# A change to a kernel

A Trainium2 kernel in raw Bass. Each change is traced through the code before it is run; then its result is given, and at the end why.

## The inputs

From the reference program:

~~~python
D_MODEL = 1024
BATCH = 1
SEQ = 128
DEPTH = 1
DEC_BATCH = 1
DEC_SEQ = 1024
PAST_LEN = 128
GRID_W = 64
GLA_HEADS = 4
GLA_KEY = D_MODEL // 2
GLA_VAL = D_MODEL
GLA_DK = GLA_KEY // GLA_HEADS
GLA_DV = GLA_VAL // GLA_HEADS
GATE_RANK = 16
GLA_TAU = 16.0
GLA_CHUNK = 64
S5_WIDTH = D_MODEL
S5_GROUP = 16
S5_GROUPS = S5_WIDTH // S5_GROUP
S5_STATE = 64
S5_CHUNK = 128
LRU_WIDTH = 3 * D_MODEL // 2
LRU_BLOCK = 128
LRU_BLOCKS = LRU_WIDTH // LRU_BLOCK
LRU_CONV = 4
LRU_C = 8.0
MLP_HIDDEN = 4 * D_MODEL
ALPHA = (2.0 * DEPTH) ** 0.25
BETA = (8.0 * DEPTH) ** -0.25
IN_WIDTHS = (GLA_KEY, GLA_KEY, GLA_VAL, GLA_VAL, 2 * GATE_RANK, S5_WIDTH, LRU_WIDTH, LRU_WIDTH, 3 * D_MODEL)
IN_COLS = sum(IN_WIDTHS)
kernel_name = "hybrid_gla_s5_rglru_flow_step"
F32 = jnp.float32
~~~

The reference program's inputs, by name, type and shape:

~~~text
x_prompt: float32 [1, 128, 1024]
x_sample: float32 [1, 1024, 1024]
state_gla: float32 [1, 1, 2, 4, 128, 256]
state_s5_re: float32 [1, 1, 2, 64, 64]
state_s5_im: float32 [1, 1, 2, 64, 64]
state_lru: float32 [1, 1, 2, 1536]
c: float32 [1, 1024]
c_ctx: float32 [1024]
w_ada: float32 [1, 1024, 6144]
b_ada: float32 [1, 6144]
w_in: float32 [1, 1024, 10272]
gla_w_gate: float32 [1, 2, 16, 512]
gla_b_gate: float32 [1, 2, 512]
gla_norm_g: float32 [1, 1024]
s5_lam_re: float32 [1, 2, 64, 64]
s5_lam_im: float32 [1, 2, 64, 64]
s5_log_step: float32 [1, 2, 64]
s5_b_re: float32 [1, 64, 64, 16]
s5_b_im: float32 [1, 64, 64, 16]
s5_c_re: float32 [1, 64, 16, 64]
s5_c_im: float32 [1, 64, 16, 64]
s5_d: float32 [1, 1024]
s5_w_glu: float32 [1, 1024, 1024]
lru_conv_w: float32 [1, 4, 1536]
lru_conv_b: float32 [1, 1536]
lru_w_a: float32 [1, 2, 12, 128, 128]
lru_b_a: float32 [1, 2, 1536]
lru_w_i: float32 [1, 2, 12, 128, 128]
lru_b_i: float32 [1, 2, 1536]
lru_lam: float32 [1, 2, 1536]
w_br_gla: float32 [1, 1024, 1024]
w_br_s5: float32 [1, 1024, 1024]
w_br_lru: float32 [1, 1536, 1024]
w_out: float32 [1, 1024, 1024]
ln1_g: float32 [1, 1024]
ln1_b: float32 [1, 1024]
ln2_g: float32 [1, 1024]
ln2_b: float32 [1, 1024]
w_mlp_in: float32 [1, 1024, 4096]
w_mlp_out: float32 [1, 4096, 1024]
~~~

## The kernel

This version passes the check below. Parts that the changes do not touch are left out, as marked.

~~~python
from contextlib import ExitStack
import numpy as np
import concourse.bass as bass
from concourse import mybir
F32 = mybir.dt.float32
F32R = mybir.dt.float32r
I32 = mybir.dt.int32
ALU = mybir.AluOpType
ACT = mybir.ActivationFunctionType
P = 128
D = 1024
KD = D // P
TC = 128
TS = 1024
T = TC + TS
NB = 3
# ... lines 17 to 21 left out
HEADS = 4
DK = 128
# ... lines 24 to 26 left out
GCH = 64
# ... lines 28 to 38 left out
GROUPS = 64
S5P = 64
S5I = 16
SCH = 8
NCH = T // SCH
# ... lines 44 to 48 left out
UW = 1024
PROJ0 = 7
AHEAD = 3
# ... lines 52 to 57 stand in the diff
(PC_W, PC_B, PC_BA, PC_BI, PC_C, PC_H0, PC_NEG, PC_NEG2) = (0, 4, 5, 7, 9, 11, 13, 15)
NPC = 17
class Chain:
    def __init__(self, eng, sem, i=0, per=0):
        self.eng, self.sem, self.base, self.per, self.n = eng, sem, i * per, per, 0
    def mark(self, ins):
        ins.then_inc(self.sem, 1)
        self.n += 1
    def sync(self):
        self.eng.wait_ge(self.sem, self.base + self.n)
    def __call__(self, ins):
        self.mark(ins)
        self.sync()
    def end(self):
        assert self.n == self.per, (self.n, self.per)
def move(dve, out, in_):
    return dve.tensor_scalar(out, in_, 1.0, None, ALU.mult)
def grid_table(pos_r, pos_c, k):
    if k < KD // 2:
        return pos_r[:, k, :].unsqueeze(2).to_broadcast([P, ROWS, GRID_W])
    return pos_c[:, k - KD // 2, :].unsqueeze(1).to_broadcast([P, ROWS, GRID_W])
def rev(ap):
# ... lines 80 to 95 stand in the diff
        self.zero = ctx.enter_context(nc.sbuf_tensor("zero", [P, 1], F32))[:, 0:1]
        self.psum = ctx.enter_context(nc.psum_tensor("bank", [P, 8 * 512], F32))
        self.bank = [self.psum[:, i * 512:(i + 1) * 512] for i in range(8)]
        self.stage, self.sems = 1, []
    def weight_buffers(self, ctx):
        self.raw, self.hi, self.lo = ([ctx.enter_context(self.nc.sbuf_tensor(f"w{self.stage}_{part}{s}", [P, UW], dt)) for s in range(2)]
                                      for part, dt in (("raw", F32), ("hi", F32R), ("lo", F32R)))
    def sem(self, name):
        self.sems.append(self.nc.alloc_semaphore(name=f"stage{self.stage}_{name}"))
        return self.sems[-1]
# ... lines 106 to 109 left out
def low_parts(pool, lo, raw, hi):
    for x in range(0, UW, UW // 4):
        part = slice(x, x + UW // 4)
        ins = pool.tensor_tensor(lo[:, part], raw[:, part], hi[:, part].bitcast(F32), ALU.subtract)
    return ins
class Stream:
    def __init__(self, core, name):
        self.core = core
        self.raw, self.hi, self.lo = [r[:] for r in core.raw], core.hi, core.lo
        self.raw_in = [core.sem(f"{name}_raw_in{s}") for s in range(2)]
        self.hi_done = core.sem(f"{name}_hi_done")
        self.split_done = core.sem(f"{name}_split_done")
        self.proj_done = core.sem(f"{name}_proj_done")
        self.bank_free = [core.sem(f"{name}_bank_free{s}") for s in range(2)]
# ... lines 124 to 131 left out
    def split(self, pool, u, par, q, groups_before, width=UW, used=None):
# ... lines 133 to 141 left out
        pool.tensor_tensor(self.lo[par][:, w], self.raw[par][:, w], self.hi[par][:, w].bitcast(F32),
                           ALU.subtract).then_inc(self.split_done, 1)
# ... lines 144 to 148 left out
    def split_lo(self, pool, u, par):
        pool.wait_ge(self.hi_done, u + 1)
        low_parts(pool, self.lo[par], self.raw[par], self.hi[par]).then_inc(self.split_done, 1)
    def project(self, pe, u, par, q, rhi, rlo, set_=None, nk=KD, k0=0, wait_split=True, start=True, stop=True,
# ... lines 153 to 156 left out
        for b in range(NB):
            if start:
                sem, base = free or (self.bank_free[set_], 3 * q)
                pe.wait_ge(sem, base + b + 1)
# ... lines 161 to 168 left out
def modulate_and_lru(core, hhi, hlo, mod, lctx, gctx):
    nc, dram = core.nc, core.dram
    with ExitStack() as ctx:
        ctx.callback(core.end_stage)
        def sb(name, shape, dt=F32):
            return ctx.enter_context(nc.sbuf_tensor(name, shape, dt))
        def sem(name):
            return core.sem(name)
        NSR, NSC = 4, 5
        S = Stream(core, "lru")
        with ExitStack() as early:
            def tmp_sb(name, shape):
                return early.enter_context(nc.sbuf_tensor(name, shape, F32))
            x = tmp_sb("x", [P, KD, T])
            pos_r = tmp_sb("pos_r", [P, KD // 2, ROWS])
            pos_c = tmp_sb("pos_c", [P, KD // 2, GRID_W])
            crow = tmp_sb("crow", [P, 2, D])
            prod = tmp_sb("prod", [P, D])
            dot = tmp_sb("dot", [P, NROW, 2])
# ... lines 188 to 195 stand in the diff
        xc_hi = sb("xc_hi", [P, T], F32R)
        xc_lo = sb("xc_lo", [P, T], F32R)
        rt = [sb(f"rt{d}", [P, T]) for d in range(2)]
# ... lines 199 to 237 left out
        with nc.Block() as block:
            @block.sync
            def _(sync):
# ... lines 241 to 300 left out
                for i in range(LBLK):
# ... lines 302 to 306 left out
                    if i == 2:
                        sync.dma_start(pre.wgate[0:64], dram["gla_wgate"]).then_inc(gla_small, 16)
                        sync.dma_start(pre.params[:], dram["gla_params"]).then_inc(gla_small, 16)
# ... lines 310 to 409 left out
            def _(act):
# ... lines 411 to 459 left out
                def decays(i):
# ... lines 461 to 463 left out
                    for d in range(2):
                        act.activation(at[d][:], rt[d][:], ACT.Exp, scale=params[:, i, PC_NEG + d:PC_NEG + d + 1])
                        act.activation(ht[d][:], rt[d][:], ACT.Exp,
                                       scale=params[:, i, PC_NEG2 + d:PC_NEG2 + d + 1]).then_inc(act_s, 1)
                    for d in range(2):
                        act.wait_ge(act_s, 2 * i + d + 1)
                        act.activation(rt[d][:], rt[d][:], ACT.Tanh,
                                       scale=params[:, i, PC_C + d:PC_C + d + 1]).then_inc(tanh_done, 1)
# ... lines 472 to 487 left out
                lam = params[:, :, PC_C:PC_C + 2]
# ... lines 489 to 538 left out
                for b in range(NB):
                    act.wait_ge(gla_mm, NB + b + 1)
                    act.activation(pre.q[:, b * BW:(b + 1) * BW], core.bank[AHEAD_BANK[NB + b]][:, 0:BW], ACT.Copy,
                                   scale=DK ** -0.5).then_inc(q_done, 1)
# ... lines 543 to 545 left out
            def _(dve):
                st = Chain(dve, dve_s)
                def coefficients():
                    dve.wait_ge(z_done, 2)
                    lam = params[:, :, PC_C:PC_C + 2]
# ... lines 551 to 577 left out
                def low_part(i):
                    dve.wait_ge(xh_done, i + 1)
                    dve.tensor_tensor(xc_lo[:, 0:TC], xc[i % 2][:, 0:TC], xc_hi[:, 0:TC].bitcast(F32), ALU.subtract)
                    dve.tensor_tensor(xc_lo[:, TC:T], xc[i % 2][:, XCS:XCS + TS], xc_hi[:, TC:T].bitcast(F32),
                                      ALU.subtract).then_inc(xl_done, 1)
# ... lines 583 to 611 left out
                def modulation():
# ... lines 613 to 632 left out
                    for n in range(NB * KD + 1):
                        if n < NB * KD:
# ... lines 635 to 637 left out
                            lo, hi = b * BW, (b + 1) * BW
# ... lines 639 to 643 left out
                        if n:
# ... lines 645 to 647 left out
                            dve.tensor_tensor(hlo[:, k, cols], h[(n - 1) % 4][:], hhi[:, k, cols].bitcast(F32),
                                              ALU.subtract).then_inc(lo_done, 1)
# ... lines 650 to 670 left out
                dve.scalar_tensor_tensor(pre.qd[:], pre.qd[:], 0.0, pre.ki[:], ALU.min, ALU.subtract).then_inc(forgot, 1)
                dve.wait_ge(forgot, 1)
                st(dve.tensor_tensor_scan(pre.ki[:], pre.run[:], pre.qd[:], 0.0, ALU.mult, ALU.add))
                half = pre.ki[:].rearrange("p (n x) -> p n x", x=P)[:, :, 0:GCH]
# ... lines 675 to 682 stand in the diff
        def sb(name, shape, dt=F32):
            return ctx.enter_context(nc.sbuf_tensor(name, shape, dt))
        def sem(name):
            return core.sem(name)
# ... lines 687 to 692 stand in the diff
        ki = [pre.ki, sb("ki1", [P, T])]
        mids = [pre.mids, sb("mids1", [P, NPAIR])]
        first = [sb(f"first{d}", [P, NPAIR]) for d in range(2)]
# ... lines 696 to 711 left out
        scale = sb("gla_scale", [P, BW])
        eps = sb("gla_eps", [P, 1])
        rr = [sb(f"rr{s}", [P, BW]) for s in range(2)]
        (small_in, state_in, band_mm, band_free, item_mm, free_act, free_dve, act_s, dve_s, ln_done, cum_done, ec_done, ke_done,
         k_free, gated, sc_mm, st_done, o_mm, o_done, sq_done, vs_done, rs_done, gm_done, rm_done, final_done, const_done) = (
            sem(n) for n in (
# ... lines 718 to 724 stand in the diff
        STEPS = [(0, n) for n in range(NPAIR)] + [(1, 0)] + [(1, n) for n in range(NPAIR - 1, 0, -1)]
        PIECES = ((0, 1, 2), (0, 2, 1))
        LAST = HEADS - 1
        FREED_AT = {n: s for s, (d, n) in enumerate(STEPS) if d}
        VALUES = [list(range(NPAIR))] + [[0, 8, 7, 6, 5, 4, 1, 2, 3]] * LAST
# ... lines 730 to 791 left out
        ITEM, FREED, AT_STEP = {}, [], {}
# ... lines 793 to 837 left out
        with nc.Block() as block:
            @block.sync
            def _(sync):
# ... lines 841 to 846 left out
                sync.sem_inc(item_mm, NB)
# ... lines 848 to 853 left out
                def load_cached(h):
                    if h:
                        sync.wait_ge(st_done, NSTEP * (h - 1) + NPAIR + 1)
                    for d in range(2):
                        sync.dma_start(cached[d][:], dram["state_gla"][HEADS * d + h]).then_inc(state_in, 16)
                def store_final(h, d):
                    sync.wait_ge(final_done, 2 * h + d + 1)
                    sync.dma_start(dram["new_gla"][HEADS * d + h], final[d][:]).then_inc(final_out[d], 16)
# ... lines 862 to 871 left out
                for e in range(2):
                    half = slice(e * S5P, (e + 1) * S5P)
                    sync.dma_start(lam[half, 2, :], dram["s5_step"][e].partition_broadcast(S5P)).then_inc(lam_in, 16)
                    for x in range(2):
                        sync.dma_start(lam[half, x, :], dram["s5_lam"][x, half]).then_inc(lam_in, 16)
# ... lines 877 to 891 left out
                for j in range(2 * NB):
                    store_y(LAST, j)
                for b in range(NB):
# ... lines 895 to 901 stand in the diff
                pool.memset(ones[:], 1.0 / DV).then_inc(const_done, 1)
                pool.memset(eps[:], 1e-5).then_inc(const_done, 1)
# ... lines 904 to 910 left out
            def _(pe):
# ... lines 912 to 924 left out
                def item(key):
# ... lines 926 to 955 left out
                    mm.then_inc(item_mm, 1)
                def scores(h, s):
# ... lines 958 to 964 left out
                    if d == 0:
                        pe.wait_ge(free_dve, value_freed(h, n))
                        if n % 3 == 0:
                            pe.wait_ge(free_act, FREED[ITEM["key", h, 0, PIECES[0].index(n // 3)]][1])
                    elif n == 0 or n % 3 == 2:
                        pe.wait_ge(free_act, FREED[ITEM["key", h, 1, PIECES[1].index(n // 3)]][1])
# ... lines 971 to 1007 left out
                for b in range(U_AHEAD):
# ... lines 1009 to 1014 left out
                    mm.then_inc(u_mm, 1)
# ... lines 1016 to 1018 left out
            def _(act):
# ... lines 1020 to 1025 left out
                def evac_band(n):
# ... lines 1027 to 1040 left out
                    elif h == LAST:
                        act.wait_ge(o_mm, NSTEP * LAST + NPAIR)
# ... lines 1043 to 1049 left out
                def evac_item(key):
# ... lines 1051 to 1054 left out
                    act.wait_ge(item_mm, ITEM[key] + 1)
# ... lines 1056 to 1066 left out
                    else:
# ... lines 1068 to 1071 left out
                        act.activation(scale[:], scale[:], ACT.Exp, scale=-0.5).then_inc(rs_done, 1)
                        return
                    ins.then_inc(free_act, 1)
                def log_gates(h, d):
                    act.wait_ge(free_act, FREED[ITEM["gate", h, d, NB - 1]][1])
# ... lines 1077 to 1079 left out
                def decays(h, d):
# ... lines 1081 to 1083 left out
                    act.activation(ki[d][:], ki[d][:], ACT.Exp, scale=-1.0 / GLA_TAU).then_inc(ec_done, 1)
                def square(h, b):
                    y = norm_band(b)
                    act.wait_ge(o_done, NSTEP * h + FREED_AT[max(NB * y, 1)] + 1)
                    if NB * h + b >= 2:
                        hb, bb = divmod(NB * h + b - 2, NB)
                        act.wait_ge(item_mm, ITEM["var", hb, 0, bb] + 1)
# ... lines 1091 to 1099 left out
                for h in range(HEADS):
                    for s in range(NSTEP):
# ... lines 1102 to 1113 left out
                        if h < LAST:
                            if s == 10:
                                log_gates(h + 1, 0)
                            if s == 13:
# ... lines 1118 to 1129 stand in the diff
                def accumulate(h, d):
                    a, c = qd[d][:], ki[d][:]
                    if d:
                        a, c = rev(a), rev(c)
                    st(dve.tensor_tensor_scan(c, run[:], a, 0.0, ALU.mult, ALU.add))
                    half = ki[d][:].rearrange("p (n x) -> p n x", x=P)[:, :, d * GCH:(d + 1) * GCH]
                    st(dve.tensor_copy(mids[d][:], half[:, :, 0 if d else GCH - 1]))
                    dve.tensor_tensor(half, half, mids[d][:].unsqueeze(2).to_broadcast([P, NPAIR, GCH]),
                                      ALU.subtract).then_inc(cum_done, 1)
# ... lines 1139 to 1150 left out
                def ended(h, d, x):
                    m = NB * (2 * h + d) + x
                    if m >= 2:
                        g, y = divmod(m - 2, NB)
                        dve.wait_ge(item_mm, ITEM["key", g // 2, g % 2, y] + 1)
# ... lines 1156 to 1163 left out
                def value(h, x):
# ... lines 1165 to 1167 left out
                    dve.wait_ge(item_mm, ITEM[key] + 1)
# ... lines 1169 to 1242 left out
                for h in range(HEADS):
                    for s in range(NSTEP):
# ... lines 1245 to 1283 left out
                        else:
                            if s in (14, 17):
                                spread(h, (s - 14) // 3)
                            if s == 16:
                                normalise(h, 0)
# ... lines 1289 to 1294 stand in the diff
                resonate(LAST, 2)
                resonate(LAST, 3)
                normalise(LAST, 2)
                resonate(LAST, 4)
                resonate(LAST, 5)
G4 = 4
# ... lines 1301 to 1307 stand in the diff
        def sb(name, shape, dt=F32):
            return ctx.enter_context(nc.sbuf_tensor(name, shape, dt))
        def sem(name):
            return core.sem(name)
# ... lines 1312 to 1317 left out
        LAST = NBT
        RESET = (NCC, NCS)
        S = Stream(core, "s5")
        S.raw, S.hi, S.lo = S.raw[::-1], S.hi[::-1], S.lo[::-1]
        pww = [sb(f"pww{c}", [P, GROUPS, SCH]) for c in "ri"]
        pq = [sb(f"pq{c}", [P, GROUPS, LAGS]) for c in "ri"]
        bb = [sb(f"bb{c}", [P, GROUPS, S5I]) for c in "ri"]
        cc = [sb(f"cc{c}", [P, GROUPS, S5I]) for c in "ri"]
# ... lines 1326 to 1329 left out
        mask = sb("mask", [P, NCH])
        ident = sb("s5_ident", [P, P])
        gate = [sb(f"gate{s}", [P, T]) for s in range(2)]
        up = [g[:].rearrange("p (s c) -> p s c", s=SCH) for g in gate]
# ... lines 1334 to 1342 stand in the diff
            blk = tmp_sb("blk", [P, P // S5I])
            blkt = tmp_sb("blkt", [P, P // S5I, S5I // 2])
            lagt = [tmp_sb(f"lagt{n}", [P, 4 * P]) for n in range(2)]
            lag0 = tmp_sb("lag0", [P, GROUPS * S5I // P, S5I])
            skip = tmp_sb("skip", [P, GROUPS * S5I // P, S5I])
            mul = tmp_sb("mul", [P, 8, 2, GROUPS])
# ... lines 1349 to 1351 left out
        wt = [sb(f"wt{c}", [P, G4 * P]) for c in "ri"]
        wtmp = sb("wtmp", [P, G4 * P])
        win = sb("win", [P, 2 * G4, P])
        HN = NCH + 2
        def out_weights(s):
            return [sb(f"ca{s}{c}", [P, G4 * LAGS * S5I]) for c in "ri"]
        def input_buffer(s):
            return sb(f"ub{s}", [P, G4, NCH])
        def table_buffer(s):
            return sb(f"tab{s}", [P, 2, G4, NCH])
        ca = [out_weights(0)]
        bblk = [[sb(f"bblk{s}{c}", [P, G4, 2 * S5I]) for c in "ri"] for s in range(2)]
        catmp = sb("catmp", [P, G4 * LAGS * S5I])
        ca += [out_weights(1)]
        rt = [sb(f"rot{n}", [P, G4, NCH]) for n in range(2)]
        coef = sb("coef", [P, G4, NCH])
        sb("s5_pad", [P, 8])
        ub, tab = [input_buffer(0)], [table_buffer(0)]
        hn = [sb(f"hn{s}", [P, 2, G4, HN]) for s in range(2)]
# ... lines 1371 to 1384 stand in the diff
        blk_clear = sem("blk_clear")
        tab_out = [sem(f"tab_out{s}") for s in range(2)]
# ... lines 1387 to 1419 left out
        with nc.Block() as block:
            @block.sync
            def _(sync):
# ... lines 1423 to 1429 left out
                for e in range(2):
                    half = slice(e * S5P, (e + 1) * S5P)
                    for c in range(2):
                        sync.dma_start(bb[c][half], dram["s5_b"][c]).then_inc(p_in, 16)
                        sync.dma_start(cc[c][half], dram["s5_c"][c]).then_inc(p_in, 16)
                sync.dma_start(init[:], dram["s5_init"]).then_inc(p_in, 16)
                sync.dma_start(ident[:], dram["ident"]).then_inc(p_in, 16)
                sync.dma_start(skip[:], dram["s5_skip"]).then_inc(p_in, 16)
# ... lines 1438 to 1442 left out
                def load_tab(n):
                    sync.wait_ge(tab_out[n // 4 % 2], 32 * (n // 8 + 1))
# ... lines 1445 to 1448 left out
                def store_tab(q):
                    sync.wait_ge(tab_done, q + 1)
                    dst = dram["s5_tab"][4 * q:4 * q + 4].rearrange("b p x g c -> p x b (g c)")
                    src = tabq[q % 2][:].rearrange("p x (b g) c -> p x b (g c)", b=4)
                    for x in range(2):
                        sync.dma_start(dst[:, x], src[:, x]).then_inc(tab_out[q % 2], 16)
# ... lines 1455 to 1462 left out
                sync.wait_ge(lag_done, 1)
                sync.dma_start(dram["kd"].rearrange("(b g) j d i -> (g j) b d i", g=P // S5I)[:, :, SCH - 1, :],
                               lag0[:]).then_inc(lag_out, 16)
# ... lines 1466 to 1474 left out
                sync.wait_ge(tab_out[0], 64)
# ... lines 1476 to 1479 left out
                sync.wait_ge(tab_out[1], 64)
                sync.wait_ge(lag_out, 16)
# ... lines 1482 to 1564 left out
            def _(pe):
# ... lines 1566 to 1632 left out
                pe.wait_ge(bb_done, 1)
                pe.wait_ge(p_in, 16 * 11)
# ... lines 1635 to 1640 left out
                mm.then_inc(lag_mm, 1)
                for b in range(BANDS_U // 2, BANDS_U + LEAD - HELD):
                    band(b)
                pe.wait_ge(lag_done, 1)
# ... lines 1645 to 1647 left out
                for n in range(LAST + 1):
# ... lines 1649 to 1660 left out
                    if n:
                        outputs(n - 1)
                    for b in bands(n, 3):
# ... lines 1664 to 1676 stand in the diff
                        S.split_hi(act, u + 2, u % 2, u // 2 + 1, (band_done, 3 * (u + 2)))
                def input_powers(c):
                    act.activation(pww[c][H1, :, ::-1], pw[c][H1, 0:SCH, :].rearrange("p l g -> p g l"), ACT.Copy)
                    act.activation(pww[c][H2], pw[c][H2, 0:SCH, :].rearrange("p l g -> p g l"), ACT.Copy).then_inc(pq_done, 1)
                def output_powers(c):
                    act.activation(pq[c][H1], pw[c][H1].rearrange("p l g -> p g l"), ACT.Copy)
                    act.activation(pq[c][H2, :, 0:1], pw[c][H2, 0:1, :].rearrange("p l g -> p g l"), ACT.Copy)
                    act.activation(pq[c][H2, :, SCH:0:-1], pw[c][H2, 1:LAGS, :].rearrange("p l g -> p g l"),
                                   ACT.Copy).then_inc(pq_done, 1)
# ... lines 1686 to 1695 left out
                def evac_gate(n):
# ... lines 1697 to 1708 left out
                    if b == NB - 1:
                        act.wait_ge(band_free, n + 1)
                        act.dma_start(dram["gates"][j], gate[par][:]).then_inc(gate_out[par], 16)
# ... lines 1712 to 1726 left out
                def resets(n):
# ... lines 1728 to 1734 left out
                    act.activation(h[H2, :, :, NCH], init[H2, :, gs], ACT.Copy).then_inc(hn_done, 1)
# ... lines 1736 to 1750 left out
                def b_blocks(n):
                    gs = slice(n * G4, (n + 1) * G4)
                    for c in range(2):
                        act.activation(bblk[n % 2][c][H1, :, 0:S5I], bb[c][H1, gs, :], ACT.Copy)
                        ins = act.activation(bblk[n % 2][c][H2, :, S5I:2 * S5I], bb[c][H2, gs, :], ACT.Copy)
                    ins.then_inc(bblk_done, 1)
# ... lines 1757 to 1763 stand in the diff
                    if b in (9, 10):
                        output_powers(b - 9)
                for b in range(BANDS_U, BANDS_U + LEAD - HELD):
                    evac_gate(b)
                act.wait_ge(tab_done, 1)
                act.wait_ge(pool_s, 4)
                evac_t(0)
                act.wait_ge(blk_clear, 1)
                b_blocks(0)
                for b in range(BANDS_U + LEAD - HELD, BANDS_U + LEAD):
                    evac_gate(b)
                act.wait_ge(tab_done, 4)
                decay(0)
                for n in range(LAST + 1):
                    for b in bands(n, 0):
                        evac_gate(b)
                    if n + 1 < NBT:
                        evac_t(n + 1)
# ... lines 1782 to 1797 left out
            @block.vector
            def _(dve):
# ... lines 1800 to 1855 stand in the diff
                st.mark(TT(ptmp[0][:], fi, bb[0][:], M))
                st(TT(ptmp[1][:], fi, bb[1][:], M))
# ... lines 1858 to 1862 left out
                dve.sem_inc(bb_done, 1)
# ... lines 1864 to 1897 left out
                def lag_zero():
# ... lines 1899 to 1905 left out
                    dve.wait_ge(lag_mm, 1)
# ... lines 1907 to 1917 left out
                    dve.sem_inc(lag_done, 1)
                for q in range(4):
# ... lines 1920 to 1922 left out
                    if q >= 2:
                        dve.wait_ge(tab_out[q % 2], 32)
                    st(move(dve, tq[:, :, :, 0], mul[:, 0, :, gs]))
                    for k in range(8):
                        n = 2 ** k
                        cnt = min(n, NCH - n)
# ... lines 1929 to 1933 left out
                        st(TT(x, tq[:, ::-1, :, 0:cnt], ms, M))
                        st(TT(dst, dst, x, A_))
                    st(dve.memset(tq[H2, :, :, RESET[1] - 1:RESET[1]], 0.0))
                    dve.sem_inc(tab_done, 1)
                    if q == 0:
                        lag_zero()
                        for s in range(2):
                            for c in range(2):
                                st.mark(dve.memset(bblk[s][c][:], 0.0))
                        st.sync()
                        dve.sem_inc(blk_clear, 1)
                dve.wait_ge(tab_out[0], 64)
                for s in range(2):
                    st.mark(dve.memset(hn[s][:, :, :, 0:2], 0.0))
                    st.mark(dve.memset(hn[s][:, :, :, NCH:HN], 0.0))
                st.sync()
                def output_weights(n):
                    gs = slice(n * G4, (n + 1) * G4)
                    if n >= 2:
                        dve.wait_ge(item_done, Y_ITEM[n - 2] + 1 + 1)
                    c4 = [v3(x[:], LAGS) for x in ca[n % 2]]
                    x4 = v3(catmp[:], LAGS)
                    cqb = [pq[c][:, gs, :].unsqueeze(3).to_broadcast([P, G4, LAGS, S5I]) for c in range(2)]
                    ccb = [cc[c][:, gs, :].unsqueeze(2).to_broadcast([P, G4, LAGS, S5I]) for c in range(2)]
# ... lines 1958 to 1964 left out
                def states(n):
# ... lines 1966 to 1990 left out
                    for x in range(2):
# ... lines 1992 to 1994 left out
                        st.mark(TT(h[H1, x, :, 2:HN], rt[0][H1], rt[1][H1], op))
                        st(TT(h[H2, x, :, NCH - 1::-1], rt[0][H2], rt[1][H2], op))
                    st.sync()
                    dve.sem_inc(rot_done, 1)
                for n in range(NBT):
                    if n == 1:
                        dve.wait_ge(const_done, 1)
                    output_weights(n)
                    states(n)
def merge_and_mlp(core, mod, x1):
    nc, dram = core.nc, core.dram
    with ExitStack() as ctx:
        ctx.callback(core.end_stage)
        def sb(name, shape, dt=F32):
            return ctx.enter_context(nc.sbuf_tensor(name, shape, dt))
        def sem(name):
            return core.sem(name)
# ... lines 2012 to 2036 left out
        (used, filled, hi_f, glu_done, dve_s, merged_done) = (
            sem(n) for n in ("used", "filled", "hi_f", "glu_done", "dve_s", "merged_done"))
# ... lines 2039 to 2152 left out
        def fill_dve(dve, n, src=None, slot=None, f=None):
# ... lines 2154 to 2157 left out
            lo, hi = ylo[:, slot, :], yhi[:, slot, :].bitcast(F32)
            if len(src.shape) == 3:
                lo, hi = (x.rearrange("p (c t) -> p c t", t=SCH) for x in (lo, hi))
            dve.tensor_tensor(lo, src, hi, ALU.subtract).then_inc(filled, 1)
        with nc.Block() as block:
# ... lines 2163 to 2375 left out
            def _(act):
# ... lines 2377 to 2468 left out
                def high(b, ks):
                    for k in ks:
                        act.wait_ge(xh_done, KD * b + k + 1)
                        for c, c0, c1 in parts(b):
                            ins = act.activation(sq[:, k, c0 - b * BW:c1 - b * BW], x1[:, k, c0:c1], ACT.Identity,
                                                 scale=gmod[:, k, c:c + 1], bias=bmod[:, k, c:c + 1])
# ... lines 2475 to 2546 left out
            def _(dve):
# ... lines 2548 to 2653 left out
                def centre(q, b):
                    dve.wait_ge(mean_mm, q + 1)
                    for half in range(2):
                        xb = x1[:, half * KD // 2:(half + 1) * KD // 2, band_cols(b)]
                        dve.tensor_tensor(xb, xb, core.bank[6][:, 0:BW].unsqueeze(1).to_broadcast([P, KD // 2, BW]),
                                          ALU.subtract).then_inc(cent_done, 1)
# ... lines 2660 to 2666 left out
                def spread_halves(q):
                    dve.wait_ge(var_mm, q)
                    for half in range(2):
                        dve.wait_ge(sq_done, 2 * q + half + 1)
# ... lines 2671 to 2681 left out
                def low(b, k):
                    dve.wait_ge(h_hi, KD * b + k + 1)
                    dve.tensor_tensor(ylo[:, k, band_cols(b)], sq[:, k, :], yhi[:, k, band_cols(b)].bitcast(F32),
                                      ALU.subtract).then_inc(lo_done, 1)
                def evac_in(n):
# ... lines 2687 to 2690 left out
                    dve.tensor_tensor(ylo[:, KD + j, band_cols(b)], asq, yhi[:, KD + j, band_cols(b)].bitcast(F32),
                                      ALU.subtract).then_inc(alo_done, 1)
# ... lines 2693 to 2766 left out
def build(nc, dram):
    with ExitStack() as ctx:
        core = Core(nc, ctx, dram)
        mod = ctx.enter_context(nc.sbuf_tensor("mod", [P, 6 * KD, 2], F32))
        with ExitStack() as hctx:
            hhi = hctx.enter_context(nc.sbuf_tensor("hhi", [P, KD, T], F32R))
            hlo = hctx.enter_context(nc.sbuf_tensor("hlo", [P, KD, T], F32R))
# ... lines 2774 to 2782 stand in the diff
def units(w, tiles):
    k, m = w.shape
    return np.ascontiguousarray(w.reshape(k // P, P, m // P, P).transpose(2, 1, 0, 3)).reshape(m // P, P, k)[tiles]
# ... lines 2786 to 2796 left out
def layout(a):
# ... lines 2798 to 2800 left out
    part = [w_in[:, cols[n]:cols[n + 1]] for n in range(9)]
    q, k, v, r, glr, u, lx, ly, gates = part
# ... lines 2803 to 2832 left out
    wgate = np.zeros((64, HEADS, DK), np.float32)
# ... lines 2834 to 2848 left out
    st = np.stack([f["state_s5_re"][0, 0], f["state_s5_im"][0, 0]])
# ... lines 2850 to 2878 left out
    for name, shape in SCRATCH.items():
        dram[name] = nc.dram_tensor(f"mid_{name}", shape, F32, kind="Internal").ap()
    for name, shape in OUTPUTS.items():
# ... lines 2882 to 2889 left out
~~~

## The check

Each version is built for the chip and then run in the instruction-level simulator with its race detector on. The run must end, and the outputs must be finite and agree with the reference within bounds. A version can fail by a data race, a semaphore race, a deadlock, NaN or inf, wrong values, a read of memory that it has not written, or a refusal by the build. The simulator fills memory that was never written with NaN and refuses most reads of bytes that still belong to an earlier tile.

## Change 1, to the kernel above

~~~diff
--- before.py
+++ after.py
@@ -52,6 +52,9 @@
 AHEAD_BANK = (0, 1, 5, 6, 7, 2, 3, 4, 0)
 GATE_BANK = (0, 1, 5)
 AHEAD_UNITS = 5
+ROUND = 1.5 * 2.0 ** 23
+C1, C2 = 6.28125, 0.0019350051879882812
+C3 = 2 * np.pi - C1 - C2
 U_AHEAD = 3
 U_BANK = (0, 1, 2)
 PAD_SLACK = 32
@@ -80,16 +83,23 @@
     return ap[:, ::-1]
 class Early:
     COLS = 4 * T + HEADS * DK + 4 * HEADS + NPAIR + T // 2 + 2 * UW
-    def __init__(self, nc, ctx):
-        def sb(name, shape, dt=F32):
+    def __init__(self, nc, lctx, ctx):
+        def sb(name, shape, dt=F32, ctx=ctx):
             return ctx.enter_context(nc.sbuf_tensor(name, shape, dt))
-        self.glr, self.q = sb("glr", [P, T]), sb("q", [P, T])
-        self.wgate = sb("wgate", [P, HEADS, DK])
+        self.lam = sb("lam", [P, 3, GROUPS], ctx=lctx)
+        self.glr = sb("glr", [P, T], ctx=lctx)
+        self.wgate = sb("wgate", [P, HEADS, DK], ctx=lctx)
+        self.q = sb("q", [P, T])
         self.params = sb("gla_params", [P, HEADS, 4])
         self.qd, self.ki = sb("qd0", [P, T]), sb("ki0", [P, T])
         self.mids = sb("mids0", [P, NPAIR])
         self.run = sb("run", [P, T], mybir.dt.bfloat16)
         self.hi, self.lo = sb("gla_hi", [P, UW], F32R), sb("gla_lo", [P, UW], F32R)
+def powers_of(pre):
+    half = LAGS * GROUPS
+    pw = [pre.glr[:, c * half:(c + 1) * half].rearrange("p (l g) -> p l g", g=GROUPS) for c in range(2)]
+    flat = pre.wgate[:].rearrange("p h d -> p (h d)")
+    return pw, [flat[:, n * GROUPS:(n + 1) * GROUPS] for n in range(8)]
 class Core:
     def __init__(self, nc, ctx, dram):
         self.nc, self.ctx, self.dram = nc, ctx, dram
@@ -188,8 +198,7 @@
             wrow = [tmp_sb(f"wrow{s}", [P, D]) for s in range(NSR)]
             wcol = [tmp_sb(f"wcol{s}", [P, UW]) for s in range(NSC)]
             h = [tmp_sb(f"h{s}", [P, BW]) for s in range(4)]
-        s5_lam = lctx.enter_context(nc.sbuf_tensor("lam", [P, 3, GROUPS], F32))
-        pre = Early(nc, gctx)
+        pre = Early(nc, lctx, gctx)
         lx = sb("lx", [P, LXW])
         ly = [sb(f"ly{s}", [P, T]) for s in range(2)]
         xc = [sb(f"xc{s}", [P, XCW]) for s in range(2)]
@@ -675,8 +684,8 @@
                 st(dve.tensor_copy(pre.mids[:], half[:, :, GCH - 1]))
                 dve.tensor_tensor(half, half, pre.mids[:].unsqueeze(2).to_broadcast([P, NPAIR, GCH]),
                                   ALU.subtract).then_inc(cum_done, 1)
-        return pre, s5_lam
-def gla(core, hhi, hlo, pre, lam):
+        return pre
+def gla(core, hhi, hlo, pre):
     nc, dram = core.nc, core.dram
     with ExitStack() as ctx:
         ctx.callback(core.end_stage)
@@ -687,6 +696,8 @@
         S = Stream(core, "gla")
         whi = S.hi + [pre.hi]
         wlo = S.lo + [pre.lo]
+        lam = pre.lam
+        pw, sm = powers_of(pre)
         glr, wgate, params, q, run = pre.glr, pre.wgate, pre.params, pre.q, pre.run
         k = sb("k", [P, T])
         qd = [pre.qd, sb("qd1", [P, T])]
@@ -718,7 +729,7 @@
                 "small_in", "state_in", "band_mm", "band_free", "item_mm", "free_act", "free_dve", "act_s", "dve_s", "ln_done",
                 "cum_done", "ec_done", "ke_done", "k_free", "gated", "sc_mm", "st_done", "o_mm", "o_done", "sq_done", "vs_done",
                 "rs_done", "gm_done", "rm_done", "final_done", "const_done"))
-        lam_in, u_mm = sem("lam_in"), sem("u_mm")
+        lam_in, u_mm, act_p, trig, pw_done = (sem(n) for n in ("lam_in", "u_mm", "act_p", "trig", "pw_done"))
         y_out = [sem(f"y_out{b}") for b in range(NB)]
         final_out = [sem(f"final_out{d}") for d in range(2)]
         NSTEP = 2 * NPAIR
@@ -895,7 +906,7 @@
                     sync.wait_ge(y_out[b], 32 * HEADS)
                 for d in range(2):
                     sync.wait_ge(final_out[d], 16 * HEADS)
-                sync.wait_ge(lam_in, 16 * 6)
+                sync.wait_ge(pw_done, 1)
                 sync.wait_ge(u_mm, U_AHEAD)
             @block.gpsimd
             def _(pool):
@@ -1118,12 +1129,75 @@
                                 decays(h + 1, 0)
                         elif s in (13, 16):
                             square(h, (s - 13) // 3)
+                        if h == LAST and s == 6:
+                            act.wait_ge(lam_in, 16 * 6)
+                            act.wait_ge(item_mm, ITEM["gate", LAST, 1, NB - 1] + 1)
+                            act.activation(sm[0], lam[:, 2, :], ACT.Exp).then_inc(act_p, 1)
+                        if h == LAST and s == 8:
+                            act.wait_ge(trig, 1)
+                            act.activation(sm[1], sm[1], ACT.Exp).then_inc(act_p, 1)
+                            act.wait_ge(trig, 2)
+                            act.activation(sm[3], sm[2], ACT.Sin).then_inc(act_p, 1)
+                            act.activation(sm[4], sm[2], ACT.Sin, scale=0.5).then_inc(act_p, 1)
                 evac_item(TAIL[0])
                 square(LAST, 2)
                 evac_item(TAIL[1])
             @block.vector
             def _(dve):
                 st = Chain(dve, dve_s)
+                TT, TS_, STT = dve.tensor_tensor, dve.tensor_scalar, dve.scalar_tensor_tensor
+                M, A_, SB = ALU.mult, ALU.add, ALU.subtract
+                re, im = lam[:, 0, :], lam[:, 1, :]
+                s_ = sm
+                def angles():
+                    dve.wait_ge(act_p, 1)
+                    st(TT(s_[1], re, s_[0], M))
+                    dve.sem_inc(trig, 1)
+                    st(TT(s_[2], im, s_[0], M))
+                    st(TS_(s_[5], s_[2], 1 / (2 * np.pi), ROUND, M, A_))
+                    st(TS_(s_[5], s_[5], ROUND, None, SB))
+                    for cst in (C1, C2, C3):
+                        st(STT(s_[2], s_[5], -float(cst), s_[2], M, A_))
+                    st(TS_(s_[2], s_[2], 3.1415925, -3.1415925, ALU.min, ALU.max))
+                    dve.sem_inc(trig, 1)
+                def first_power():
+                    dve.wait_ge(act_p, 4)
+                    st(TT(s_[4], s_[4], s_[4], M))
+                    st(TS_(s_[4], s_[4], -2.0, 1.0, M, A_))
+                    st.mark(dve.memset(pw[0][:, 0, :], 1.0))
+                    st.mark(dve.memset(pw[1][:, 0, :], 0.0))
+                    st.mark(TT(pw[0][:, 1, :], s_[1], s_[4], M))
+                    st(TT(pw[1][:, 1, :], s_[1], s_[3], M))
+                def input_factors(part):
+                    ar, ai = pw[0][:, 1, :], pw[1][:, 1, :]
+                    if part == 0:
+                        st.mark(TT(s_[0], re, re, M))
+                        st(TT(s_[2], im, im, M))
+                        st(TT(s_[0], s_[0], s_[2], A_))
+                        st.mark(dve.reciprocal(s_[0], s_[0]))
+                        st(TS_(s_[5], ar, 1.0, None, SB))
+                        st.mark(TT(s_[2], s_[5], re, M))
+                        st(TT(s_[6], ai, im, M))
+                        return
+                    st(TT(s_[2], s_[2], s_[6], A_))
+                    st(TT(s_[6], s_[2], s_[0], M))
+                    st.mark(TT(s_[2], ai, re, M))
+                    st(TT(s_[7], s_[5], im, M))
+                    st(TT(s_[2], s_[2], s_[7], SB))
+                    st(TT(s_[7], s_[2], s_[0], M))
+                def powers(base):
+                    cnt = base
+                    pr = pw[0][:, base:base + 1, :].to_broadcast([P, cnt, GROUPS])
+                    pi = pw[1][:, base:base + 1, :].to_broadcast([P, cnt, GROUPS])
+                    xr, xi = pw[0][:, 1:1 + cnt, :], pw[1][:, 1:1 + cnt, :]
+                    orr, oi = pw[0][:, base + 1:base + 1 + cnt, :], pw[1][:, base + 1:base + 1 + cnt, :]
+                    a, b = (k[:, x * T // 2:x * T // 2 + cnt * GROUPS].rearrange("p (a g) -> p a g", g=GROUPS) for x in range(2))
+                    st.mark(TT(orr, pr, xr, M))
+                    st.mark(TT(a, pi, xi, M))
+                    st.mark(TT(oi, pr, xi, M))
+                    st(TT(b, pi, xr, M))
+                    st.mark(TT(orr, orr, a, SB))
+                    st(TT(oi, oi, b, A_))
                 def forget(h, d):
                     dve.wait_ge(ln_done, 2 * h + d + 1)
                     st(dve.scalar_tensor_tensor(qd[d][:], qd[d][:], 0.0, ki[d][:], ALU.min, ALU.subtract))
@@ -1289,6 +1363,16 @@
                             if s == 17:
                                 resonate(h, 0)
                                 resonate(h, 1)
+                            if s == 7:
+                                angles()
+                            if s == 9:
+                                first_power()
+                            if s in (10, 11):
+                                input_factors(s - 10)
+                            if 12 <= s < 15:
+                                powers(2 ** (s - 12))
+                            if s == 15:
+                                dve.sem_inc(pw_done, 1)
                 collect(LAST, NSTEP - 1)
                 normalise(LAST, 1)
                 spread(LAST, 2)
@@ -1301,7 +1385,7 @@
 NBT = GROUPS // G4
 LAGS = SCH + 1
 KW = SCH * S5I
-def s5_and_gates(core, hhi, hlo, lam):
+def s5_and_gates(core, hhi, hlo, pre):
     nc, dram = core.nc, core.dram
     with ExitStack() as ctx:
         ctx.callback(core.end_stage)
@@ -1334,9 +1418,7 @@
         with ExitStack() as early:
             def tmp_sb(name, shape):
                 return early.enter_context(nc.sbuf_tensor(name, shape, F32))
-            tmp_sb("lam_gap", [P, 3, GROUPS])
-            sm = [tmp_sb(f"sm{n}", [P, GROUPS])[:] for n in range(8)]
-            pw = [tmp_sb(f"pw{c}", [P, LAGS, GROUPS]) for c in "ri"]
+            pw, sm = powers_of(pre)
             ptmp = [tmp_sb(f"ptmp{n}", [P, GROUPS, S5I]) for n in range(2)]
             cs = [tmp_sb(f"cs{n}", [P, 2, GROUPS]) for n in range(2)]
             sq = tmp_sb("phsq", [P, 2, GROUPS])
@@ -1371,14 +1453,14 @@
         wias = [sb(f"wia{s}", [P, G4, P]) for s in range(2)]
         ub += [input_buffer(s) for s in (1, 2)]
         tab += [table_buffer(1)]
-        yb = [sb(f"yb{s}", [P, G4, NCH]) for s in range(2)]
+        yb = [pre.glr[:, s * G4 * NCH:(s + 1) * G4 * NCH].rearrange("p (g c) -> p g c", c=NCH) for s in range(2)]
         kst = [sb(f"kst{s}", [32, G4, KW]) for s in range(2)]
         v = sb("s5v", [P, 2, G4, NCH])
-        (p_in, act_p, trig, dve_s, pw_done, pq_done, bb_done, lag_mm, lag_done, lag_out, tab_done, tab_in0, tab_in1,
+        (p_in, dve_s, pq_done, bb_done, lag_mm, lag_done, lag_out, tab_done, tab_in0, tab_in1,
          band_done, band_free, item_done, item_free, w_done, w_free, wt_done, ca_done, pool_s, coef_done, bblk_done,
          scan_done, rot_done, fin_s, hn_done, kd_out, y_out0, y_out1, fin_out, const_done) = (
             sem(n) for n in (
-                "p_in", "act_p", "trig", "dve_s", "pw_done", "pq_done", "bb_done", "lag_mm", "lag_done", "lag_out",
+                "p_in", "dve_s", "pq_done", "bb_done", "lag_mm", "lag_done", "lag_out",
                 "tab_done", "tab_in0", "tab_in1", "band_done", "band_free", "item_done", "item_free", "w_done", "w_free",
                 "wt_done", "ca_done", "pool_s", "coef_done", "bblk_done", "scan_done", "rot_done", "fin_s", "hn_done",
                 "kd_out", "y_out0", "y_out1", "fin_out", "const_done"))
@@ -1664,13 +1746,6 @@
                         band(b)
             @block.scalar
             def _(act):
-                st = Chain(act, act_p)
-                st(act.activation(sm[0][:], lam[:, 2, :], ACT.Exp))
-                act.wait_ge(trig, 1)
-                st(act.activation(sm[1][:], sm[1][:], ACT.Exp))
-                act.wait_ge(trig, 2)
-                st(act.activation(sm[3][:], sm[2][:], ACT.Sin))
-                st(act.activation(sm[4][:], sm[2][:], ACT.Sin, scale=0.5))
                 def ahead(n):
                     u, b = divmod(n, NB)
                     if b == NB - 1 and u + 2 < UNITS:
@@ -1757,7 +1832,6 @@
                 for b in range(BANDS_U):
                     evac_u(b)
                     if b == 6:
-                        act.wait_ge(pw_done, 1)
                         act.wait_ge(p_in, 16 * 11)
                     if b in (6, 7):
                         input_powers(b - 6)
@@ -1800,56 +1874,7 @@
                 st = Chain(dve, dve_s)
                 TT, TS_, STT = dve.tensor_tensor, dve.tensor_scalar, dve.scalar_tensor_tensor
                 M, A_, SB = ALU.mult, ALU.add, ALU.subtract
-                re, im = lam[:, 0, :], lam[:, 1, :]
                 s_ = sm
-                dve.wait_ge(act_p, 1)
-                st(TT(s_[1], re, s_[0], M))
-                dve.sem_inc(trig, 1)
-                ROUND = 1.5 * 2.0 ** 23
-                C1, C2 = 6.28125, 0.0019350051879882812
-                C3 = 2 * np.pi - C1 - C2
-                st(TT(s_[2], im, s_[0], M))
-                st(TS_(s_[5], s_[2], 1 / (2 * np.pi), ROUND, M, A_))
-                st(TS_(s_[5], s_[5], ROUND, None, SB))
-                for cst in (C1, C2, C3):
-                    st(STT(s_[2], s_[5], -float(cst), s_[2], M, A_))
-                st(TS_(s_[2], s_[2], 3.1415925, -3.1415925, ALU.min, ALU.max))
-                dve.sem_inc(trig, 1)
-                dve.wait_ge(act_p, 4)
-                st(TT(s_[4], s_[4], s_[4], M))
-                st(TS_(s_[4], s_[4], -2.0, 1.0, M, A_))
-                st.mark(dve.memset(pw[0][:, 0, :], 1.0))
-                st.mark(dve.memset(pw[1][:, 0, :], 0.0))
-                st.mark(TT(pw[0][:, 1, :], s_[1], s_[4], M))
-                st(TT(pw[1][:, 1, :], s_[1], s_[3], M))
-                ar, ai = pw[0][:, 1, :], pw[1][:, 1, :]
-                st.mark(TT(s_[0], re, re, M))
-                st(TT(s_[2], im, im, M))
-                st(TT(s_[0], s_[0], s_[2], A_))
-                st.mark(dve.reciprocal(s_[0], s_[0]))
-                st(TS_(s_[5], ar, 1.0, None, SB))
-                st.mark(TT(s_[2], s_[5], re, M))
-                st(TT(s_[6], ai, im, M))
-                st(TT(s_[2], s_[2], s_[6], A_))
-                st(TT(s_[6], s_[2], s_[0], M))
-                st.mark(TT(s_[2], ai, re, M))
-                st(TT(s_[7], s_[5], im, M))
-                st(TT(s_[2], s_[2], s_[7], SB))
-                st(TT(s_[7], s_[2], s_[0], M))
-                for base, lo, cnt in ((1, 1, 1), (2, 1, 2), (4, 1, 4)):
-                    pr = pw[0][:, base:base + 1, :].to_broadcast([P, cnt, GROUPS])
-                    pi = pw[1][:, base:base + 1, :].to_broadcast([P, cnt, GROUPS])
-                    xr, xi = pw[0][:, lo:lo + cnt, :], pw[1][:, lo:lo + cnt, :]
-                    orr, oi = pw[0][:, base + lo:base + lo + cnt, :], pw[1][:, base + lo:base + lo + cnt, :]
-                    a, b = (x[:].rearrange("p g i -> p (g i)")[:, 0:cnt * GROUPS].rearrange("p (a g) -> p a g", g=GROUPS)
-                            for x in ptmp)
-                    st.mark(TT(orr, pr, xr, M))
-                    st.mark(TT(a, pi, xi, M))
-                    st.mark(TT(oi, pr, xi, M))
-                    st(TT(b, pi, xr, M))
-                    st.mark(TT(orr, orr, a, SB))
-                    st(TT(oi, oi, b, A_))
-                dve.sem_inc(pw_done, 1)
                 dve.wait_ge(p_in, 16 * 11)
                 fr = s_[6].unsqueeze(2).to_broadcast([P, GROUPS, S5I])
                 fi = s_[7].unsqueeze(2).to_broadcast([P, GROUPS, S5I])
@@ -2774,9 +2799,9 @@
             core.weight_buffers(hctx)
             with ExitStack() as lctx:
                 with ExitStack() as gctx:
-                    pre, lam = modulate_and_lru(core, hhi, hlo, mod, lctx, gctx)
-                    gla(core, hhi, hlo, pre, lam)
-                s5_and_gates(core, hhi, hlo, lam)
+                    pre = modulate_and_lru(core, hhi, hlo, mod, lctx, gctx)
+                    gla(core, hhi, hlo, pre)
+                s5_and_gates(core, hhi, hlo, pre)
         x1 = ctx.enter_context(nc.sbuf_tensor("x1", [P, KD, T], F32))
         core.weight_buffers(ctx)
         merge_and_mlp(core, mod, x1)
~~~

### Trace

1. The diff, in order.
 - ROUND and C1 to C3 become module constants.
 - `Early` puts `lam`, `glr` and `wgate` in `lctx`, and `q` and the rest in `gctx`. `powers_of` views `glr` as `pw` and `wgate` as `sm`.
 - `modulate_and_lru` returns `pre`, and `gla` takes it.
 - `gla` gains semaphores `act_p`, `trig` and `pw_done`. Sync's last `lam_in` wait becomes a `pw_done` wait.
 - ACT gains four activations in head LAST at s 6 and 8.
 - DVE gains `angles`, `first_power`, `input_factors` and `powers` at s 7 to 15, with scratch in `k`.
 - `s5_and_gates` loses `lam_gap`, eight `sm`, two `pw` and its own `yb` (now in `glr`), and loses the blocks on ACT and DVE that computed the powers.
 - `build` passes `pre` on.

2. View sizes. LAGS = 9 and GROUPS = 64, so one half is 576 words, and two are 1152 = T, the width of `glr`. `wgate` has 4*128 = 512 words = 8*64. `yb` needs 2*4*144 = 1152 words, which is also `glr`. All three fit exactly.

3. Can the first `sm` write hit a live `wgate`? ACT waits `item_mm >= ITEM["gate", LAST, 1, NB-1] + 1` before `sm[0]`, and the Trainium skill states that matmuls complete in program order. The last gate matmul is therefore done. `lam` is covered by `lam_in` at 96, the total of its six DMAs. DVE first touches `glr` after `act_p` reaches 4, which follows that same wait. The overlay inside `gla` is ordered.

4. Handshake. ACT s 6 makes `act_p` 1. DVE s 7 waits for 1 and raises `trig` to 1, then 2. ACT s 8 waits for both and brings `act_p` to 2, 3, 4. DVE s 9 waits for 4. Each wait has its increment in an earlier step of the other engine. No printed line closes a cycle.

5. Dependent DVE operations. In `first_power`, `s_[4]` is squared, then synced, then scaled, then synced, before `pw[0][:, 1, :]` is formed. `input_factors(0)` ends with `st(...)`, and that sync also covers the marked writes. `powers(1)`, `(2)` and `(4)` write rows 2, 3 to 4 and 5 to 8, and read rows 1 up to base. Row 8 is the last of 9. Those reads are all of finished rows.

6. Scratch in `k`: `powers` writes columns 0:cnt*64 and 576:576+cnt*64 at s 12 to 14. Is head LAST's k still wanted then? The calls of `ended` stand in lines left out. PE needs the last d = 1 key piece by s 13 (n = 5), so the use is close to over, but the printed lines do not settle it.

7. SBUF addresses in `s5_and_gates`. The persistent base rises by `glr` + `wgate` = 1664 words. The temporaries lose 192 + 512 + 1152 = 1856 words at their front. After `early` closes, `wt` and its followers are allocated over the temporaries. The relative placement of the two sets thus moves by 1856 words. Which later buffer now lies on which temporary?

8. Temporaries after the change, in words from the shared base:
 - `ptmp` 0-2048, `cs` to 2304, `phsq` to 2432
 - `blk` (8) to 2440, `blkt` (8*8) to 2504, `lagt` (2*512) to 3528
 - `lag0` (8*16) to 3656, `skip` to 3784
 - `mul` (8*2*64 = 1024) 3784-4808
 The hidden lines 1349 to 1351 come after `mul` and do not move it.

 Followers:
 - `wt` 0-1024, `wtmp` to 1536, `win` (2*4*128) to 2560
 - `ca[0]` (2*4*9*16 = 1152) to 3712
 - `bblk`, four buffers of 4*32 = 128 words: 3712-4224

 So `bblk` covers `mul` from word 0 to 440 of it. All sizes are multiples of 8 words, so alignment to 32 bytes does not move the sums.

9. The same sums before the change: `ptmp` 1856-3904, `cs` to 4160, `phsq` to 4288, and `mul` 5640-6664. `bblk` at 3712-4224 lay on `ptmp`, `cs` and `phsq`, which the set-up of `mul` appears to have finished with by then. `mul` lay under `ca[1]` and `rt`, which are written after the table loop. The old placement agrees with the passing code.

10. Is `mul` still live when `bblk` is written? The DVE loop `for q in range(4)` starts each trip with `move(dve, tq[:, :, :, 0], mul[:, 0, :, gs])`, and the doubling steps read `ms`. Only at q == 0, after `tab_done` reaches 1, does it run `dve.memset(bblk[s][c][:], 0.0)` four times, sync, and `dve.sem_inc(blk_clear, 1)`. Trips q = 1, 2 and 3 then read `mul[:, 0, :, gs]`, whose first 128 words are at 3784-3912, inside `bblk[0][0]` and `bblk[0][1]`. The memsets have zeroed them on all partitions. On one engine, with the sync between, this is ordered, but it destroys the tables.

11. Another engine joins in. ACT runs `act.wait_ge(tab_done, 1)`, `act.wait_ge(pool_s, 4)`, `evac_t(0)`, `act.wait_ge(blk_clear, 1)`, `b_blocks(0)`. The last writes `bblk[0][c][H1, :, 0:S5I]` and `bblk[0][c][H2, :, S5I:2*S5I]`. For c = 0 these lie in 3712-3840, for c = 1 in 3840-3968. ACT's wait for `tab_done` 4 comes only later, before `decay(0)`. DVE at q = 1 meanwhile reads `mul[:, 0, :, 16:32]`: re at 3800-3816, im at 3864-3880. With c = 0, g = 2 the H2 half writes 3712+64+16 to +32 = 3792-3808, which meets the re range. Nothing orders ACT's write against that DVE read: `blk_clear` precedes both.

12. Other moved overlaps. `tabq` also slides down against `hn`, whose memsets wait only for `tab_out[0]`. Its offset depends on hidden lines, so it stays open. Space grows by 1664 - 1152 = 512 words of persistent data, a total that cannot be formed here.

13. Weighing. The handshake and the overlay in `gla` are ordered; `k` is open. In the S5 stage `bblk` now lies on live `mul`: zeroed factors would make wrong tables, and the ACT write against DVE's reads is unordered. The race detector should meet that pair before outputs are compared. The forecast is a data race, with wrong values behind it.

Verdict before the run: it fails with a data race (chance of passing: 7 in 100).

### Result

The version read memory that it had not written, or went out of bounds.

~~~text
RuntimeError: Attempt to read data for sbuf tensor mul (id: 142) accessed memory that's potentially conflicting with
  - bblk0r (line 1393, 
~~~

## Trying a fix

Step 10 found it: `mul`, named by the error, is read after `bblk0r` overwrites it. The message is cut after "line 1393". A repair can put bblk on finished `lagt`, with waits for `lag0`, `blk` and likely `tabq`; restoring the whole gap could exhaust SBUF.

~~~diff
--- before.py
+++ after.py
@@ -1442,6 +1442,6 @@
         def table_buffer(s):
             return sb(f"tab{s}", [P, 2, G4, NCH])
+        bblk = [[sb(f"bblk{s}{c}", [P, G4, 2 * S5I]) for c in "ri"] for s in range(2)]
         ca = [out_weights(0)]
-        bblk = [[sb(f"bblk{s}{c}", [P, G4, 2 * S5I]) for c in "ri"] for s in range(2)]
         catmp = sb("catmp", [P, G4 * LAGS * S5I])
         ca += [out_weights(1)]
@@ -1842,10 +1842,11 @@
                 act.wait_ge(tab_done, 1)
                 act.wait_ge(pool_s, 4)
+                act.wait_ge(blk_clear, 1)
                 evac_t(0)
-                act.wait_ge(blk_clear, 1)
                 b_blocks(0)
                 for b in range(BANDS_U + LEAD - HELD, BANDS_U + LEAD):
                     evac_gate(b)
                 act.wait_ge(tab_done, 4)
+                act.wait_ge(tab_out[0], 64)
                 decay(0)
                 for n in range(LAST + 1):
@@ -1969,4 +1970,6 @@
                         dve.sem_inc(blk_clear, 1)
                 dve.wait_ge(tab_out[0], 64)
+                dve.wait_ge(tab_out[1], 64)
+                dve.wait_ge(lag_out, 16)
                 for s in range(2):
                     st.mark(dve.memset(hn[s][:, :, :, 0:2], 0.0))
~~~

`bblk` moves to words 2560-3072, inside `lagt` at 2504-3528, which `lag_zero` has likely finished with. `ca[0]` then covers `lag0` and part of `mul`, but is written after the table loop and the new `lag_out` wait. No space is added. The risks are left-out temporaries and writers: a Pool write or a later buffer on a moved temporary may still be unordered, and `evac_t(0)` now waits for `blk_clear`. Chance of passing: 56 in 100.

The patched version passed the check.

The pass confirms that `bblk` is now clear of live `mul`, which cures the fault; it was not run on a chip. That `lag_zero` is done with `lagt`, and the need for the `tab_out` waits and for the earlier `blk_clear` wait, are guesses at left-out lines. The `lag_out` wait rests on the printed DMA that reads `lag0`, which lies under `ca[0]`. No run tested those hunks alone. `evac_t(0)` now starts only after the memsets of `bblk`. The repair did not strictly need `bblk` on `lagt`: clearing `bblk` after the table loop, which was not tried, would also keep its writes off live `mul`.

## Why change 1 failed

The deciding rule is the check's: it refuses most reads of bytes that belong to another tensor. Before the change, `bblk` lay on `ptmp`, `cs` and `phsq`, and `mul` lay under `ca[1]` and `rt`, which are written after the table loop. By the code a chip would be harmed too: the memset zeroes factors that trips 1 to 3 still read (not run).

The trace in hindsight. The trace reached the cause in steps 8 to 10, and its offsets recount correctly. Step 13 ranked a possible race over a certain event: "The race detector should meet that pair before outputs are compared." It forgot the check's stated refusal.

Step 10 already held the certain event. The memset and the later `mul` read are on one engine with `st.sync()` between, so the read follows the overwrite on every schedule. It was described only as something that "destroys the tables", that is, as wrong values.

Step 11's race is sound but conditional: ACT must first pass `act.wait_ge(pool_s, 4)`, `evac_t(0)` and `act.wait_ge(blk_clear, 1)` before `b_blocks(0)` writes. No run shows it. The patched version does not have it, since `bblk` no longer lies on `mul`. Step 12 left `tabq` against `hn` open; the patched version adds a wait there, but no run shows that it was needed.

To carry over. When a change adds, deletes, resizes or reorders buffers in a closed allocation scope or among those that follow it, lay out its temporaries and their successors again, and find each successor written while the temporary under it is still read. If that write and a later read are ordered and the check refuses such a read, as it does most, forecast the checker's ownership refusal ahead of a wrong value and of any race that comes only after that read.
